# A change to a kernel

A Trainium2 kernel in Tile for eight cores. Each change is traced through the code before it is run; then its result is given, and at the end why.

## The inputs

From the reference program:

~~~python
D_MODEL = 1024
BATCH = 1
SEQ = 256
DEPTH = 2
CTX_LEN = 256
GRID_W = 64
HEAD_DIM = 64
ROPE_THETA = 10000.0
EPS = 1e-6
Q_BLOCK = 128
N_BRANCH = 4
BRANCH_WIDTH = 256
A_HEADS = 4
A_KV_HEADS = 2
B_HEADS = 4
B_Q_RANK = 256
B_KV_RANK = 128
B_NOPE = 64
B_ROPE = 32
B_V = 64
C_HEADS = 4
C_KV_HEADS = 2
WINDOW = 128
WIN_BLOCK = 128
POOL_WINDOWS = (2, 4, 8, 16)
POOL_GROUPS = 4
POOL_DIM = 64
D_FF = ((8 * D_MODEL + 3 * 256 - 1) // (3 * 256)) * 256
IN_SPLITS = (A_HEADS * HEAD_DIM, A_KV_HEADS * HEAD_DIM, A_KV_HEADS * HEAD_DIM,
             B_Q_RANK, B_KV_RANK, B_ROPE,
             C_HEADS * HEAD_DIM, C_KV_HEADS * HEAD_DIM, C_KV_HEADS * HEAD_DIM,
             POOL_GROUPS * POOL_DIM, N_BRANCH * D_MODEL)
D_IN = sum(IN_SPLITS)
kernel_name = 'hybrid_prefix_diffusion_block'
_drawn_inputs = setup_float32
def setup_float32(seed: int = 0) -> dict:
    key = jax.random.key(0)
    ks = iter(jax.random.split(key, 32))
    f32 = jnp.float32
    L = DEPTH
    def nrm(shape, fan_in):
        return jax.random.normal(next(ks), shape, f32) * fan_in ** -0.5
    def gain(shape, noise=0.02):
        return 1.0 + noise * jax.random.normal(next(ks), shape, f32)
    return {
        'x': jax.random.normal(next(ks), (BATCH, SEQ, D_MODEL), f32),
        'c': jax.random.normal(next(ks), (BATCH, D_MODEL), f32),
        'ctx': jax.random.normal(next(ks), (BATCH, CTX_LEN, D_MODEL), f32),
        'c_ctx': jax.random.normal(next(ks), (D_MODEL,), f32),
        'ada_w': nrm((L, D_MODEL, 6 * D_MODEL), D_MODEL),
        'ada_b': 0.02 * jax.random.normal(next(ks), (L, 6 * D_MODEL), f32),
        'mix_pre_g': gain((L, D_MODEL)),
        'mix_post_g': gain((L, D_MODEL)),
        'ffn_pre_g': gain((L, D_MODEL)),
        'ffn_post_g': gain((L, D_MODEL)),
        'w_in': nrm((L, D_MODEL, D_IN), D_MODEL),
        'a_qn_g': gain((L, HEAD_DIM)),
        'a_kn_g': gain((L, HEAD_DIM)),
        'b_qa_g': gain((L, B_Q_RANK)),
        'b_kva_g': gain((L, B_KV_RANK)),
        'b_w_qb': nrm((L, B_Q_RANK, B_HEADS * (B_NOPE + B_ROPE)), B_Q_RANK),
        'b_w_kvb': nrm((L, B_KV_RANK, B_HEADS * (B_NOPE + B_V)), B_KV_RANK),
        'c_sink': jax.random.normal(next(ks), (L, C_HEADS), f32),
        'd_w_pool': nrm((L, POOL_GROUPS, POOL_DIM, POOL_DIM), POOL_DIM),
        'd_scale': gain((L, POOL_GROUPS * POOL_DIM), 0.1),
        'w_branch': nrm((L, N_BRANCH, BRANCH_WIDTH, D_MODEL), BRANCH_WIDTH),
        'w_out': nrm((L, D_MODEL, D_MODEL), D_MODEL),
        'w_ffn1': nrm((L, D_MODEL, D_FF), D_MODEL),
        'w_ffn3': nrm((L, D_MODEL, D_FF), D_MODEL),
        'w_ffn2': nrm((L, D_FF, D_MODEL), D_FF),
    }
def setup_float32(seed=0):
    import zlib
    import numpy as np
    out = dict(_drawn_inputs(seed))
    spreads = {}
    factors = {'mix_pre_g': 3.89,
     'mix_post_g': 3.946,
     'ffn_pre_g': 3.545,
     'ffn_post_g': 4.506,
     'a_qn_g': 8.0,
     'a_kn_g': 8.0,
     'b_qa_g': 8.0,
     'b_kva_g': 8.0,
     'c_sink': 8.0}
    for name, (base, spread) in spreads.items():
        noise = np.random.default_rng([zlib.crc32(name.encode()), seed]).standard_normal(out[name].shape)
        drawn = base * np.exp(spread * noise) if base else spread * noise
        out[name] = jnp.asarray(drawn.astype(out[name].dtype))
    for name, factor in factors.items():
        out[name] = (out[name] * factor).astype(out[name].dtype)
    return out
def setup_inputs():
    return {k: jnp.asarray(v).astype(jnp.bfloat16) for k, v in setup_float32(0).items()}
~~~

## The kernel

This version passes the check below. Parts that the changes do not touch are left out, as marked.

~~~python
import numpy as np
import ml_dtypes
from concourse import mybir
import concourse.bass as bass
F32 = mybir.dt.float32
F16 = mybir.dt.float16
BF = mybir.dt.bfloat16
ALU = mybir.AluOpType
AF = mybir.ActivationFunctionType
AX = mybir.AxisListType
EPS = 1e-6
X, C = 0, 1
def input_shard_spec():
    ax = ("core_a", "core_b", "hbm")
    return {
        "ada_w": (None, ax, None),
        "w_ffn1": (None, None, ax),
        "w_ffn3": (None, None, ax),
        "w_ffn2": (None, ax, None),
    }
def _host_tables():
    pos = np.arange(256)
# ... lines 23 to 30 left out
    c32, s32 = rope(32)
    perf = np.zeros((8, 128, 576), np.float32)
    band = np.zeros((8, 128, 2, 128), np.float16)
    mask = np.zeros((8, 128, 256), ml_dtypes.bfloat16)
    for pid in range(8):
        s, h = pid // 4, pid % 4
        for tb, off, w in ((c64, 0, 64), (s64, 192, 64), (c32, 384, 32), (s32, 480, 32)):
            for i, t in enumerate((s, 0, 1)):
                perf[pid, :, off + i * w: off + (i + 1) * w] = tb[t * 128:(t + 1) * 128]
        win = (2, 4, 8, 16)[h]
        lo = win // 2
        hi = win - lo - 1
        B = np.zeros((256, 256))
        for i in range(256):
            a, b = max(i - lo, 0), min(i + hi + 1, 256)
            B[a:b, i] = 1.0 / (b - a)
            B[i, i] -= 1.0
        band[pid] = B[:, s * 128:(s + 1) * 128].reshape(2, 128, 128).transpose(1, 0, 2).astype(np.float16)
        q = s * 128 + np.arange(128)
        rel = np.abs(q[:, None] - pos[None]) <= 128
        mask[pid] = np.where(rel, 0.0, -1e30).astype(ml_dtypes.bfloat16)
    return perf, band, mask
def kernel(tc, ins, outs):
    nc = tc.nc
    out = outs[0]
    G8 = [list(range(8))]
    perf_np, band_np, mask_np = _host_tables()
    eye = np.eye(128)
    d_perf = nc.inline_tensor(perf_np, name="c_perf")
    d_band = nc.inline_tensor(band_np, name="c_band")
    d_mask = nc.inline_tensor(mask_np, name="c_mask")
    d_if = nc.inline_tensor(eye.astype(np.float32), name="c_eyef")
    d_ih = nc.inline_tensor(np.concatenate([eye, 0.5 * eye], 1).astype(np.float16), name="c_eyeh")
    epsr = np.zeros((128, 32))
    rem = 1024.0 * EPS
    for i in range(3):
        v = float(np.float32(rem).astype(ml_dtypes.bfloat16))
        epsr[i] = v
        rem -= v
    d_ib = nc.inline_tensor(np.concatenate([eye, np.full((128, 128), 1.0 / 1024), epsr], 1).astype(ml_dtypes.bfloat16), name="c_eyeb")
    pid = nc.partition_id()
    h_ = pid % 4
# ... lines 73 to 76 left out
    with es:
# ... lines 78 to 84 left out
        def wt(shape, dt, tag, bufs=1):
            return wp.tile(shape, dt, tag=tag, name=tag, bufs=bufs)
        def kt(shape, dt, tag, bufs=2):
            return kp.tile(shape, dt, tag=tag, name=tag, bufs=bufs)
        def ct(shape, dt, name):
            return cp.tile(shape, dt, name=name)
        def mm_ps(shape, dt=F32):
            return pmm.tile(shape, dt, tag="mm", name="mmps")
        def at_ps(shape, dt=F32):
            return pat.tile(shape, dt, tag="at", name="atps")
        def sm_ps(shape, dt=F32):
            return psm.tile(shape, dt, tag="sm", name="smps")
        V, S, T, P = nc.vector, nc.scalar, nc.tensor, nc.gpsimd
# ... lines 98 to 100 left out
        SYNC = mybir.DependencyInfo(mybir.DependencyClass.Sync, mybir.DependencyReason.DATA)
# ... lines 102 to 109 left out
        def fence(*engs):
            with ExitStack() as st:
                for e in engs:
                    i = last_on(e)
                    if i is not None:
                        st.enter_context(tc.issue_after(i))
                yield
        def hold(d, ins):
            tc.add_manual_dep(d.ins, ins.ins.name, SYNC)
            return d
        def rsq(dst, src, eps):
            p, n = dst.shape
            x = kp.tile([p, n], F32, tag=f"rsx{n}", name="rsx", bufs=2)
            t = kp.tile([p, n], F32, tag=f"rst{n}", name="rst", bufs=2)
            V.tensor_scalar(x[:], src, eps, None, ALU.add)
            V.tensor_scalar(dst.bitcast(I32), x[:].bitcast(I32), -0.5, float(0x5F1FFFF9), ALU.mult, ALU.add)
            for a, m in ((1.68191391, -0.703952253), (1.5, -0.5)):
                V.tensor_tensor(t[:], dst, dst, ALU.mult)
                V.scalar_tensor_tensor(t[:], t[:], m, x[:], ALU.mult, ALU.mult)
                V.scalar_tensor_tensor(dst, t[:], a, dst, ALU.add, ALU.mult)
        r_mA = rp.tile([128, 8, 32], F32, name="r_mA")
        r_sh = rp.tile([128, 2, 1344], F16, name="r_sh")
        r_mB = r_sh[:].rearrange("p a b -> p (a b)")[:, 0:2560].bitcast(F32).rearrange("p (a b) -> p a b", a=8)
        big = rp.tile([128, 4, 8, 256], F16, tag="big", name="big")
        r_h0 = [[big[:, 2 * i + p] for p in range(2)] for i in range(2)]
        r_h1 = [rp.tile([128, 8, 256], F16, name=f"r_h1{i}") for i in range(2)]
        zdt = [F32, F16]
        r_z1 = [[rp.tile([128, 2, 672], F32, name=f"r_z10{i}") for i in range(2)],
                [r_sh[:, i].rearrange("p (t c) -> p t c", t=2) for i in range(2)]]
        r_z2 = [[rp.tile([128, 2, 256], zdt[l], name=f"r_z2{l}{i}") for i in range(2)] for l in range(2)]
        sts = [(0, X), (0, C), (1, X)]
        r_o, r_g, r_h2, r_f = {}, {}, {}, {}
        def recv_tiles(l, st):
            k = (l, st)
            r_o[k] = rp.tile([128, 8, 64], F16, tag=f"r_o{st}", name=f"r_o{l}{st}")
            r_g[k] = rp.tile([128, 8, 128], F16, tag=f"r_g{st}", name=f"r_g{l}{st}")
            r_h2[k] = rp.tile([128, 8, 8, 32], F16, tag=f"r_h2{st}", name=f"r_h2{l}{st}")
            r_f[k] = rp.tile([128, 8, 256], F16, tag=f"r_f{st}", name=f"r_f{l}{st}")
            return [r_o[k], r_g[k], r_h2[k], r_f[k]]
        allr = [r_mA, r_sh, big, *r_h1, *r_z1[0], *[a for b in r_z2 for a in b],
                *recv_tiles(0, X), *recv_tiles(0, C)]
        ces = ExitStack()
        cc = ces.enter_context(tc.collective(replica_groups=G8, shared_outs=[a[:] for a in allr], sems=20))
        sem_i = [0]
        CC = [cc]
        def bcast(pairs, kind, pat):
            cc = CC[0]
            sem = cc.sems[sem_i[0]]
            sem_i[0] += 1
            tot = 0
            for o, i in pairs:
                tot += cc.remote_dma_broadcast_einops(o, i, remote_sem=sem, **{kind: pat})
            cc.wait_inc(sem, tot, acquire=[o for o, _ in pairs])
        cT = ct([128, 2], BF, "cT")
        dma2(out=cT[:, 0:1], in_=ins["c"][0, bass.ds(pid * 128, 128)].unsqueeze(1))
        dma(out=cT[:, 1:2], in_=ins["c_ctx"][bass.ds(pid * 128, 128)].unsqueeze(1))
        ada = [None, None]
        ada[0] = wt([128, 6144], BF, "wo")
        dma2(out=ada[0][:, 0:2048], in_=ins["ada_w"][0, :, 0:2048])
        xin = ct([64, 1024], BF, "xin")
        dma(out=xin[0:32, :], in_=ins["x"][0, bass.ds(pid * 32, 32), :])
        dma(out=xin[32:64, :], in_=ins["ctx"][0, bass.ds(pid * 32, 32), :])
        idf = ct([128, 128], F32, "idf")
        dma(out=idf[:], in_=d_if[:, :])
        idb2 = ct([128, 288], BF, "idb2")
        dma(out=idb2[:], in_=d_ib[:, :])
        idb, ones, epsr_ = idb2[:, 0:128], idb2[:, 128:256], idb2[:, 256:288]
        prA = ct([96, 128], BF, "prA")
        dma(out=prA[:], in_=ins["ada_b"].rearrange("l (a b) -> (l a) b", b=128))
        prG = ct([64, 128], BF, "prG")
        for i, n in enumerate(("mix_pre_g", "mix_post_g", "ffn_pre_g", "ffn_post_g")):
            P.dma_start(out=prG[16 * i:16 * i + 16, :], in_=ins[n].rearrange("l (a b) -> (l a) b", b=128))
        def load_w(l):
            w = {}
            wi = ins["w_in"][l].rearrange("(k p) c -> p k c", p=128)
            w["wz"] = wt([128, 8, 308], BF, "wz")
            dma(out=w["wz"][:, :, 0:84], in_=wi[:, :, bass.ds(pid * 84 + 256, 84)])
            dma(out=w["wz"][:, :, 84:116], in_=wi[:, :, bass.ds(pid * 32 + 1184, 32)])
            dma(out=w["wz"][:, :, 116:180], in_=wi[:, :, bass.ds(h_ * 64 + 1440, 64)])
            dma(out=w["wz"][:, :, 180:244], in_=wi[:, :, bass.ds(h_ * 64, 64)])
            dma(out=w["wz"][:, :, 244:308], in_=wi[:, :, bass.ds(h_ * 64 + 928, 64)])
            return w
        chain = []
        def bg(out, in_, after=None):
            d = dma(out=out, in_=in_)
            if after is not None:
                hold(d, after)
            if len(chain) >= 2:
                hold(d, chain[-2])
            chain.append(d)
            return d
        def load_wg(l, w, after=None):
            wi = ins["w_in"][l].rearrange("(k p) c -> p k c", p=128)
            w["wg"] = wt([128, 8, 512], BF, "wg")
            for q in range(2):
                bg(w["wg"][:, 4 * q:4 * q + 4, :], wi[:, 4 * q:4 * q + 4, bass.ds(pid * 512 + 1696, 512)], after)
        idh2 = ct([128, 256], F16, "idh2")
        idh, halfh = idh2[:, 0:128], idh2[:, 128:256]
        sm = {}
        def load_small():
            sm["wqb"] = ct([128, 2, 2, 96], BF, "wqb")
            for l in range(2):
                dma(out=sm["wqb"][:, l], in_=ins["b_w_qb"][l].rearrange("(k p) c -> p k c", p=128)[:, :, bass.ds(h_ * 96, 96)])
# ... lines 213 to 227 left out
        def prep(l, w):
            zd = zdt[l]
            scf = ct([128, 4], F32, f"scf{l}")
            S.copy(scf[:, 0:2], sm["sc"][:, 2 * l:2 * l + 2])
            S.copy(scf[:, 2:3], sm["sc"][:, 4 + l:5 + l])
            S.copy(scf[:, 3:4], sm["sc"][:, 6 + l:7 + l])
            w["sink"] = scf[:, 3:4]
            w["sink8"] = ct([128, 1], F32, f"sks{l}")
            S.mul(w["sink8"][:], scf[:, 3:4], 8.0)
            w["wqf"] = ct([128, 2, 96], zd, f"wqf{l}")
            for k in range(2):
                S.activation(w["wqf"][:, k, :], sm["wqb"][:, l, k, :], AF.Copy, scale=scf[:, k:k + 1])
            w["wkf"] = ct([128, 128], zd, f"wkf{l}")
            S.activation(w["wkf"][:], sm["wkv"][:, l, :], AF.Copy, scale=scf[:, 2:3])
            g3 = ct([128, 3, 64], zd, f"g3{l}")
            S.copy(g3[:, 0, :], sm["gr"][:, l, 0:64])
            S.copy(g3[:, 1:3, :], sm["gr"][:, l, 64:128].unsqueeze(1).to_broadcast([128, 2, 64]))
            w["g3"] = g3
            cs = ct([128, 3, 2, 64], zd, f"cs{l}")
            sn = ct([128, 3, 2, 64], zd, f"sn{l}")
            pc64 = perf[:, 0:192].rearrange("p (a d) -> p a d", a=3)
            ps64 = perf[:, 192:384].rearrange("p (a d) -> p a d", a=3)
            V.tensor_tensor(cs[:, :, 0, :], pc64, g3[:], ALU.mult)
            S.copy(cs[:, :, 1, :], pc64)
            for a, b in ((0, 32), (32, 0)):
                V.tensor_tensor(sn[:, :, 0, a:a + 32], ps64[:, :, a:a + 32], g3[:, :, b:b + 32], ALU.mult)
            S.copy(sn[:, :, 1, :], ps64)
            w["cs"], w["sn"] = cs, sn
            if l == 0:
                w["cs32"] = perf[:, 384:480].rearrange("p (a d) -> p a d", a=3)
                w["sn32"] = perf[:, 480:576].rearrange("p (a d) -> p a d", a=3)
            else:
                p32 = ct([128, 2, 3, 32], F16, "p32")
                S.copy(p32[:].rearrange("p a b c -> p (a b c)"), perf[:, 384:576])
                w["cs32"], w["sn32"] = p32[:, 0], p32[:, 1]
            w["wpool"] = ct([64, 64], F16, f"wpool{l}")
            V.scalar_tensor_tensor(w["wpool"][:], sm["pw"][:, l, 0, :], 0.5, sm["pw"][:, l, 1, :], ALU.mult, ALU.mult)
        def load_rest(l, w):
            w["wb"] = wt([128, 2, 512], BF, "wb")
            b_ = pid // 2
            dh_ = pid % 2
            src = ins["w_branch"][l, bass.ds(b_, 1), :, bass.ds(dh_ * 512, 512)].rearrange("a (k p) c -> p (a k) c", p=128)
            bg(w["wb"][:], src)
            w["wo"] = wt([128, 8, 1024], BF, "wo")
            so = ins["w_out"][l].rearrange("(k p) c -> p k c", p=128)
            for q in range(4):
                bg(w["wo"][:, 2 * q:2 * q + 2, :], so[:, 2 * q:2 * q + 2, :])
            w13 = wt([128, 2, 8, 352], BF, "w13")
            w["w1"] = w13[:, 0]
            w["w3"] = w13[:, 1]
            s1 = ins["w_ffn1"][l].rearrange("(k p) c -> p k c", p=128)
            s3 = ins["w_ffn3"][l].rearrange("(k p) c -> p k c", p=128)
            for q in range(2):
                bg(w["w1"][:, 4 * q:4 * q + 4, :], s1[:, 4 * q:4 * q + 4, :])
                bg(w["w3"][:, 4 * q:4 * q + 4, :], s3[:, 4 * q:4 * q + 4, :])
            w["w2"] = wt([128, 3, 1024], BF, "w2")
            bg(w["w2"][:, 0:2, :], ins["w_ffn2"][l, 0:256, :].rearrange("(k p) c -> p k c", p=128))
            bg(w["w2"][0:96, 2, :], ins["w_ffn2"][l, 256:352, :])
        W = [None, None]
        W[0] = load_w(0)
        perf = ct([128, 576], F32, "perf")
        band = ct([128, 2, 128], F16, "band")
        mask = ct([128, 256], BF, "mask")
        dma(out=idh2[:], in_=d_ih[:, :])
        dma(out=perf[:], in_=d_perf[bass.ds(pid, 1), :, :].rearrange("a p c -> (a p) c"))
# ... lines 293 to 296 left out
        S.activation(th[:], cf[:], AF.Tanh, scale=0.5)
        sl = ct([128, 2], F32, "sl")
        V.tensor_scalar(sl[:], th[:], 0.5, 0.5, ALU.mult, ALU.add)
        V.tensor_tensor(sl[:], sl[:], cf[:], ALU.mult)
        shl = ct([128, 2, 2], F16, "shl")
        V.tensor_copy(shl[:, 0, :], sl[:])
        V.tensor_tensor(shl[:, 1, :], sl[:], shl[:, 0, :], ALU.subtract)
        mods = [ct([128, 48, 2], F32, f"mods{l}") for l in range(2)]
        def ada_mm(aw, lo, n, dst):
            ps = mm_ps([128, n, 2, 2])
            for i in range(n):
                T.matmul(ps[:, i].rearrange("p a b -> p (a b)"), lhsT=aw[:, (lo + i) * 128:(lo + i + 1) * 128],
                         rhs=shl[:].rearrange("p a b -> p (a b)"), start=True, stop=True)
            V.tensor_copy(dst, ps[:, :, 0, :])
            V.tensor_tensor(dst, dst, ps[:, :, 1, :], ALU.add)
        mA = ct([128, 16, 2], F32, "mA")
        ada_mm(ada[0], 0, 16, mA[:])
        bcast([(r_mA[:], mA[:].rearrange("p a b -> p (a b)"))], "repeat", "R p f -> S p R f")
        pcA = ct([128, 96], F32, "pcA")
        pcG = ct([128, 64], F32, "pcG")
        pp = sm_ps([128, 160], BF)
        T.transpose(pp[:, 0:96], prA[:], idb[0:96, 0:96])
        T.transpose(pp[:, 96:160], prG[:], idb[0:64, 0:64])
        S.copy(pcA[:], pp[:, 0:96])
        S.copy(pcG[:], pp[:, 96:160])
        xf = kt([64, 1024], F32, "fs", 1)
        ss0 = ct([64, 1], F32, "ss0")
        S.activation(xf[:], xin[:], AF.Square, accum_out=ss0[:])
        rr0 = ct([64, 1], F32, "rr0")
        rsq(rr0[:], ss0[:], 1024 * EPS)
        V.tensor_scalar(rr0[:], rr0[:], 32.0, None, ALU.mult)
        V.tensor_scalar(xf[:], xin[:], rr0[:, 0:1], None, ALU.mult)
        xn = kt([128, 2, 8, 32], F32, "t1", 1)
        xT = [ct([128, 8, 32], F32, f"xT{i}") for i in range(2)]
        xps = mm_ps([128, 8, 64])
        for k in range(8):
            T.transpose(xps[:, k, :], xf[:, k * 128:(k + 1) * 128], idf[0:64, 0:64])
        for st in range(2):
            V.tensor_copy(xn[:, st], xps[:, :, st * 32:st * 32 + 32])
        xps = mm_ps([128, 8, 64], BF)
        for k in range(8):
            T.transpose(xps[:, k, :], xin[:, k * 128:(k + 1) * 128], idb[0:64, 0:64])
        for st in range(2):
            S.copy(xT[st][:], xps[:, :, st * 32:st * 32 + 32])
        def mod_sum(dst, rbuf, l, lo, n, off):
            V.tensor_reduce(dst, rbuf[:, :, off:off + 2 * n].rearrange("p r f -> p f r"), AX.X, ALU.add)
            V.tensor_tensor(mods[l][:, lo:lo + n, :], mods[l][:, lo:lo + n, :],
                            pcA[:, 48 * l + lo:48 * l + lo + n].unsqueeze(2).to_broadcast([128, n, 2]), ALU.add)
        def fl(l, lo, n):
            return mods[l][:, lo:lo + n, :].rearrange("p a b -> p (a b)")
        mod_sum(fl(0, 0, 16), r_mA, 0, 0, 16, 0)
        par = [dict(), dict()]
        def mkpar(l, name, modi, gi, plus1):
            t = ct([128, 8, 2], F32, f"{name}{l}")
            g = pcG[:, 16 * gi + 8 * l:16 * gi + 8 * l + 8].unsqueeze(2).to_broadcast([128, 8, 2])
            m = mods[l][:, modi * 8:modi * 8 + 8, :]
            if plus1:
                V.tensor_scalar(t[:], m, 1.0, None, ALU.add)
                V.tensor_tensor(t[:], t[:], g, ALU.mult)
            else:
                V.tensor_tensor(t[:], m, g, ALU.mult)
            par[l][name] = t
        mkpar(0, "a1", 1, 0, True)
        def bk(t, st):
            return t[:, :, st:st + 1].to_broadcast([128, 8, 32])
        for st in (C, X):
            hf = kt([128, 8, 32], F32, "hf", 1)
            V.tensor_tensor(hf[:], xn[:, st], bk(par[0]["a1"], st), ALU.mult)
            V.tensor_tensor(hf[:], hf[:], bk(mods[0][:, 0:8, :], st), ALU.add)
            hs = kt([128, 2, 8, 32], F16, "hs0", 1)
            V.tensor_copy(hs[:, 0], hf[:])
            V.tensor_tensor(hs[:, 1], hf[:], hs[:, 0], ALU.subtract)
            for p in range(2):
                bcast([(r_h0[st][p], hs[:, p])], "repeat", "R p k t -> S p k (R t)")
        def mods_rest():
            mB = ct([128, 80, 2], F32, "mB")
            ada_mm(ada[0], 16, 32, mB[:, 0:32])
            ada_mm(ada[1], 0, 24, mB[:, 32:56])
            ada_mm(ada[1], 24, 24, mB[:, 56:80])
            bcast([(r_mB, mB[:].rearrange("p a b -> p (a b)"))], "repeat", "R p f -> S p R f")
        def mods_sum():
            mod_sum(fl(0, 16, 32), r_mB, 0, 16, 32, 0)
            mod_sum(fl(1, 0, 48), r_mB, 1, 0, 48, 64)
            mkpar(0, "ga1", 2, 1, False)
            mkpar(0, "a2", 4, 2, True)
            mkpar(0, "ga2", 5, 3, False)
            mkpar(1, "a1", 1, 0, True)
            mkpar(1, "ga1", 2, 1, False)
            mkpar(1, "a2", 4, 2, True)
            mkpar(1, "ga2", 5, 3, False)
        KV = {}
        def z_phase(l, st):
            w = W[l]["wz"]
            full = (l == 0 or st == X)
            npass = 2 if l == 0 else 1
            def hT(sl, p, k):
                return r_h0[st][p][:, k, sl] if l == 0 else r_h1[st][:, k, sl]
            zs1 = kt([128, 2, 84], zdt[l], f"zs1{l}")
            zs2 = kt([128, 2, 32], zdt[l], f"zs2{l}")
            for t in range(2):
                ps = mm_ps([128, 116])
                for p in range(npass):
                    for k in range(8):
                        T.matmul(ps[:], lhsT=hT(slice(128 * t, 128 * t + 128), p, k), rhs=w[:, k, 0:116],
                                 start=(p == 0 and k == 0), stop=(p == npass - 1 and k == 7))
                e1 = S.copy(zs1[:, t, :], ps[:, 0:84])
                e2 = V.tensor_copy(zs2[:, t, :], ps[:, 84:116])
            bcast([(r_z1[l][st][:, :, :], zs1[:]), (r_z2[l][st][:], zs2[:])], "repeat", "R p t c -> S p t (R c)")
            qk = kt([128, 3, 2, 64], zdt[l], f"qk{l}")
            ss = kt([128, 8], F32, "ss")
            u = None
            if full:
                junk = kt([128, 256], F32, "junk", 1)
                ps = mm_ps([128, 128])
                for p in range(npass):
                    for k in range(8):
                        T.matmul(ps[:], lhsT=hT(bass.ds(s_ * 128, 128), p, k), rhs=w[:, k, 180:308],
                                 start=(p == 0 and k == 0), stop=(p == npass - 1 and k == 7))
                S.copy(qk[:, 0].rearrange("p a d -> p (a d)"), ps[:])
                S.activation(junk[:, 0:64], ps[:, 0:64], AF.Square, scale=0.125, accum_out=ss[:, 0:1])
                u = kt([128, 2, 64], F16, "u")
                ps = mm_ps([128, 2, 64])
                for t in range(2):
                    for k in range(8):
                        T.matmul(ps[:, t, :], lhsT=hT(slice(128 * t, 128 * t + 128), 0, k), rhs=w[:, k, 116:180],
                                 start=(k == 0), stop=(k == 7))
                S.copy(u[:].rearrange("p a c -> p (a c)"), ps[:].rearrange("p a c -> p (a c)"))
            else:
                V.memset(ss[:, 0:4], 1.0)
            return dict(u=u, qk=qk, full=full, ss=ss, act=e1, dve=e2)
        def rope(out, t, cs, sn, tmp):
# ... lines 428 to 431 left out
            V.tensor_tensor(out, t, tmp, ALU.add)
        def post(l, st, z):
            w = W[l]
            zd = zdt[l]
# ... lines 436 to 505 left out
            KV[(l, st)] = dict(qkT=qkT, qkbT=qkbT, v=[v[0], [vb[:, t, :] for t in range(2)], v[1]], u=z["u"])
        def attn(l, st):
            w = W[l]
            me = KV[(l, st)]
            srcs = [KV[(l, C)]] + ([me] if st == X else [])
            nk = 2 * len(srcs)
            os_ = kt([128, 8, 64], F16, "os")
            S_, st_, pb_, pT_ = [], [], [], []
            for b in (0, 2, 1):
                ps = at_ps([128, nk * 128])
                S_.append((b, ps))
                for i, kvs in enumerate(srcs):
                    o = ps[:, i * 256:(i + 1) * 256]
                    if b == 1:
                        lh, rh = me["qkbT"][:, 0, :], kvs["qkbT"][:, 1:3, :]
                    else:
                        r0 = 0 if b == 0 else 64
                        lh, rh = me["qkT"][r0:r0 + 64, 0, :], kvs["qkT"][r0:r0 + 64, 1:3, :]
                    msk = (b == 2 and i == 1)
                    T.matmul(o, lhsT=lh, rhs=rh.rearrange("p a b -> p (a b)"), start=True, stop=not msk, skip_group_check=True)
                    if msk:
                        T.matmul(o, lhsT=idb, rhs=mask[:], start=False, stop=True, skip_group_check=True)
            dp = mm_ps([64, 128])
            for t in range(2):
                T.matmul(dp[:], lhsT=me["u"][:, t, :], rhs=band[:, t, :], start=(t == 0), stop=(t == 1))
            for b, ps in S_:
                sc = 96 ** -0.5 if b == 1 else 0.125
                stt = kt([128, 4], F32, "ast", 6)
                st_.append(stt)
                V.reduce_max(stt[:, 0:1], ps[:], axis=AX.X)
                if b == 2:
                    V.tensor_scalar(stt[:, 0:1], stt[:, 0:1], w["sink8"][:, 0:1], -sc, ALU.max, ALU.mult)
                else:
                    V.tensor_scalar(stt[:, 0:1], stt[:, 0:1], -sc, None, ALU.mult)
                pb = kt([128, 512], F16, "pb", 3)
                pb_.append(pb)
                S.activation(pb[:, 0:nk * 128], ps[:], AF.Exp, bias=stt[:, 0:1], scale=sc, accum_out=stt[:, 1:2])
                if b == 2:
                    S.activation(stt[:, 2:3], w["sink"], AF.Exp, bias=stt[:, 0:1])
            dT = kt([64, 128], F16, "dT")
            V.tensor_copy(dT[:], dp[:])
            po = sm_ps([128, 4, 64])
            for n, (b, ps) in enumerate(S_):
                pt = mm_ps([128, nk, 128], F16)
                for i in range(nk):
                    T.transpose(pt[:, i, :], pb_[n][:, i * 128:(i + 1) * 128], idh)
                pT = kt([128, 4, 128], F16, "pT", 3)
                V.tensor_copy(pT[:, 0:nk], pt[:])
                pT_.append(pT)
                stt = st_[n]
                if b == 2:
                    V.tensor_tensor(stt[:, 1:2], stt[:, 1:2], stt[:, 2:3], ALU.add)
                V.reciprocal(stt[:, 3:4], stt[:, 1:2])
            T.matmul(po[:, 3, :], lhsT=dT[:], rhs=w["wpool"][:], start=True, stop=True)
            V.tensor_copy(os_[:, 6:8, :], po[:, 3, :].unsqueeze(1).to_broadcast([128, 2, 64]))
            for n, (b, ps) in enumerate(S_):
                for i in range(nk):
                    T.matmul(po[:, b, :], lhsT=pT_[n][:, i, :], rhs=srcs[i // 2]["v"][b][i % 2], start=(i == 0), stop=(i == nk - 1))
                V.tensor_scalar(os_[:, 2 * b:2 * b + 2, :], po[:, b, :].unsqueeze(1).to_broadcast([128, 2, 64]), st_[n][:, 3:4], 0.5, ALU.mult, ALU.mult)
            bcast([(r_o[(l, st)][:], os_[:])], "rearrange", "R p S f -> S p R f")
        pf_act, pf_dve = [], []
        def gates(l, st, jj, gt=None):
            wg = W[l]["wg"]
            if gt is None:
                gt = kt([128, 4, 256], F16, "gt")
            ps = mm_ps([128, 2, 256])
            for j2 in range(2):
                j = jj * 2 + j2
                for k in range(8):
                    rh = r_h0[st][0][:, k, :] if l == 0 else r_h1[st][:, k, :]
                    T.matmul(ps[:, j2, :], lhsT=wg[:, k, j * 128:(j + 1) * 128], rhs=rh, start=(k == 0), stop=(k == 7))
            S.activation(gt[:, jj * 2:jj * 2 + 2, :].rearrange("p a b -> p (a b)"), ps[:].rearrange("p a b -> p (a b)"), AF.Tanh, scale=0.5)
            return gt
        def merge(l, st, gt):
            wb = W[l]["wb"]
            ob = r_o[(l, st)]
            ps = at_ps([128, 2, 256], F16)
            for s in range(2):
                for ft in range(2):
                    T.transpose(ps[:, ft, s * 128:(s + 1) * 128],
                                ob[:, 4 * s + 2 * ft:4 * s + 2 * ft + 2, :].rearrange("p a b -> p (a b)"), idh)
            oT = kt([128, 2, 256], F16, "oT", 1)
            V.tensor_copy(oT[:], ps[:])
            gs = kt([128, 8, 4, 32], F16, "gs", 1)
            for jj in range(2):
                ps = mm_ps([128, 2, 256])
                for j2 in range(2):
                    j = jj * 2 + j2
                    for ft in range(2):
                        T.matmul(ps[:, j2, :], lhsT=wb[:, ft, j * 128:(j + 1) * 128], rhs=oT[:, ft, :], start=(ft == 0), stop=(ft == 1))
                for j2 in range(2):
                    j = jj * 2 + j2
                    V.scalar_tensor_tensor(gs[:, :, j, :], gt[:, j, :].rearrange("p (s t) -> p s t", s=8), 1.0,
                                           ps[:, j2, :].rearrange("p (s t) -> p s t", s=8), ALU.add, ALU.mult)
            bcast([(r_g[(l, st)][:], gs[:].rearrange("p s j t -> p s (j t)"))], "rearrange", "R p S f -> S p R f")
        def mean_r(src, tag):
            sq = kt([128, 8, 32], BF, "sqm")
            S.activation(sq[:].rearrange("p a b -> p (a b)"), src.rearrange("p a b -> p (a b)"), AF.Square)
            ms = sm_ps([128, 32])
            T.matmul(ms[:], lhsT=ones, rhs=epsr_, start=True, stop=False)
            for k in range(8):
                T.matmul(ms[:], lhsT=ones, rhs=sq[:, k, :], start=False, stop=(k == 7))
            y = kt([128, 32], F32, "rmy")
            t = kt([128, 32], F32, "rmt")
            q = kt([128, 32], F32, "rmq")
            V.tensor_scalar(y[:].bitcast(I32), ms[:].bitcast(I32), -0.5, float(0x5F3759DF), ALU.mult, ALU.add)
            V.tensor_tensor(t[:], y[:], y[:], ALU.mult)
            V.tensor_tensor(t[:], t[:], ms[:], ALU.mult)
            V.tensor_scalar(q[:], t[:], 0.37524673, -1.25158872, ALU.mult, ALU.add)
            V.tensor_tensor(q[:], q[:], t[:], ALU.mult)
            V.scalar_tensor_tensor(q[:], q[:], 1.87634282, y[:], ALU.add, ALU.mult)
            return q[:].unsqueeze(1).to_broadcast([128, 8, 32])
        def upd(l, st, y, ga):
            r = mean_r(y, "y")
            t = kt([128, 8, 32], F32, "upd")
            V.tensor_tensor(t[:], y, bk(par[l][ga], st), ALU.mult)
            V.tensor_tensor(t[:], t[:], r, ALU.mult)
            V.tensor_tensor(xT[st][:], xT[st][:], t[:], ALU.add)
        def nextn(l, st, a, shi, rbuf, tokmajor=False):
            t = kt([128, 8, 32], F32, "upd")
            r = mean_r(xT[st][:], "x")
            V.tensor_tensor(t[:], xT[st][:], bk(par[l][a], st), ALU.mult)
            V.tensor_tensor(t[:], t[:], r, ALU.mult)
            hs = kt([128, 8, 32], F16, "hs")
            V.tensor_tensor(hs[:], t[:], bk(mods[l][:, shi * 8:shi * 8 + 8, :], st), ALU.add)
            if tokmajor:
                bcast([(rbuf[:], hs[:])], "repeat", "R p k t -> S p k (R t)")
            else:
                bcast([(rbuf[:].rearrange("p r k t -> p r (k t)"), hs[:].rearrange("p k t -> p (k t)"))], "repeat", "R p f -> S p R f")
        def wout(l, st):
            wo = W[l]["wo"]
            gb = r_g[(l, st)]
            t1 = kt([128, 4, 128], F32, "t1", 1)
            V.tensor_tensor(t1[:], gb[:, 0:4, :], gb[:, 4:8, :], ALU.add)
            g = kt([128, 8, 32], F16, "g")
            gv = g[:].rearrange("p (d j) t -> p d (j t)", d=2)
            V.tensor_tensor(gv, t1[:, 0:2, :], t1[:, 2:4, :], ALU.add)
            ps = mm_ps([128, 8, 32])
            for m in range(8):
                for k in range(8):
                    T.matmul(ps[:, m, :], lhsT=wo[:, k, m * 128:(m + 1) * 128], rhs=g[:, k, :], start=(k == 0), stop=(k == 7))
            upd(l, st, ps[:], "ga1")
            nextn(l, st, "a2", 3, r_h2[(l, st)])
        def ffn_up(l, st):
            w = W[l]
            h2 = r_h2[(l, st)]
            u = kt([128, 3, 256], F16, "uu", 2)
            for j in range(3):
                m = 128 if j < 2 else 96
                ps = at_ps([128, 2, 256])
                for i, wn in enumerate(("w1", "w3")):
                    for k in range(8):
                        T.matmul(ps[0:m, i, :], lhsT=w[wn][:, k, j * 128:j * 128 + m], rhs=h2[:, :, k, :], start=(k == 0), stop=(k == 7))
                t = kt([128, 256], F16, "ft")
                pf_act.append(S.activation(t[0:m], ps[0:m, 0, :], AF.Tanh, scale=0.5))
                v = kt([128, 256], F32, "fv", 1)
                pf_dve.append(V.scalar_tensor_tensor(v[0:m], t[0:m], 1.0, ps[0:m, 0, :], ALU.add, ALU.mult))
                V.tensor_tensor(u[0:m, j, :], v[0:m], ps[0:m, 1, :], ALU.mult)
            return u
        def ffn_down(l, st, u):
            w = W[l]
            fs = kt([128, 8, 8, 32], F16, "fs", 1)
            pss = [mm_ps([128, 2, 256]) for _ in range(4)]
            def part(m, ks):
                for k in ks:
                    kk = 128 if k < 2 else 96
                    T.matmul(pss[m // 2][:, m % 2, :], lhsT=w["w2"][0:kk, k, m * 128:(m + 1) * 128], rhs=u[0:kk, k, :],
                             start=(k == 0 and m % 2 == 0), stop=(k == 2 and m % 2 == 1), skip_group_check=True)
            for m in range(8):
                part(m, (0, 1))
            for mm in range(4):
                part(2 * mm, (2,))
                part(2 * mm + 1, (2,))
                o = fs[:, :, 2 * mm:2 * mm + 2, :].rearrange("p s m t -> p m s t")
                i_ = pss[mm][:].rearrange("p m (s t) -> p m s t", s=8)
                if mm % 2 == 0:
                    S.copy(o, i_)
                else:
                    V.tensor_copy(o, i_)
            bcast([(r_f[(l, st)][:], fs[:].rearrange("p s m t -> p s (m t)"))], "rearrange", "R p S f -> S p R f")
        def ffn_tail(l, st):
            fb = r_f[(l, st)]
            ps = mm_ps([128, 8, 32])
            for r in range(8):
                T.matmul(ps[:].rearrange("p a b -> p (a b)"), lhsT=halfh, rhs=fb[:, r, :], start=(r == 0), stop=(r == 7))
            upd(l, st, ps[:], "ga2")
            if l == 0:
                nextn(1, st, "a1", 0, r_h1[st], True)
        zc = z_phase(0, C)
        zx = z_phase(0, X)
        load_wg(0, W[0], zx["act"])
        hold(dma(out=band[:], in_=d_band[bass.ds(pid, 1), :, :, :].rearrange("a p t c -> (a p) t c")), zx["act"])
        dma(out=mask[:], in_=d_mask[bass.ds(pid, 1), :, :].rearrange("a p c -> (a p) c"))
        for q in range(2):
            bg(ada[0][:, 2048 + 2048 * q:4096 + 2048 * q], ins["ada_w"][0, :, 2048 + 2048 * q:4096 + 2048 * q])
        ada[1] = wt([128, 6144], BF, "w13")
        for q in range(3):
            bg(ada[1][:, 2048 * q:2048 * q + 2048], ins["ada_w"][1, :, 2048 * q:2048 * q + 2048])
        with tc.issue_after(zc["act"].ins), tc.issue_after(zc["dve"].ins):
            prep(0, W[0])
        gc = gates(0, C, 0)
        post(0, C, zc)
        gates(0, C, 1, gc)
        post(0, X, zx)
        gx = gates(0, X, 0)
        attn(0, C)
        gates(0, X, 1, gx)
        attn(0, X)
        load_rest(0, W[0])
        with fence(T, V, P):
            mods_rest()
        with fence(T, V):
            merge(0, C, gc)
        with fence(T, V):
            merge(0, X, gx)
        mods_sum()
        wout(0, C)
        wout(0, X)
        W[1] = load_w(1)
        load_wg(1, W[1])
        uc = ffn_up(0, C)
        ffn_down(0, C, uc)
        ux = ffn_up(0, X)
        load_rest(1, W[1])
        with fence(T):
            ffn_tail(0, C)
        with fence(T):
            ffn_down(0, X, ux)
        with tc.issue_after(pf_act[0].ins), tc.issue_after(pf_dve[0].ins):
            prep(1, W[1])
        zc = z_phase(1, C)
        post(1, C, zc)
        ffn_tail(0, X)
        zx = z_phase(1, X)
        gx = gates(1, X, 0)
        gates(1, X, 1, gx)
        post(1, X, zx)
        ces.close()
        r_fb = rp.tile([32, 2, 8, 512], BF, tag="big", name="r_fin")
        r_fin = [r_fb[:, i] for i in range(2)]
        CC[0] = es.enter_context(tc.collective(replica_groups=G8, shared_outs=[a[:] for a in recv_tiles(1, X) + [r_fb]], sems=6))
        sem_i[0] = 0
        attn(1, X)
        merge(1, X, gx)
        wout(1, X)
        ux = ffn_up(1, X)
        ffn_down(1, X, ux)
        fb = r_f[(1, X)]
        ps = mm_ps([128, 8, 32])
        for r in range(8):
            T.matmul(ps[:].rearrange("p a b -> p (a b)"), lhsT=halfh, rhs=fb[:, r, :], start=(r == 0), stop=(r == 7))
        r = mean_r(ps[:], "y")
        t = kt([128, 8, 32], F32, "upd")
        V.tensor_tensor(t[:], ps[:], bk(par[1]["ga2"], X), ALU.mult)
        xb = kt([128, 8, 32], BF, "xb", 1)
        xo = kt([32, 2, 512], BF, "latT0", 1)
        for i in range(2):
            sl = slice(4 * i, 4 * i + 4)
            V.tensor_tensor(t[:, sl], t[:, sl], r[:, sl], ALU.mult)
            V.tensor_tensor(xb[:, sl], xT[X][:, sl], t[:, sl], ALU.add)
            ps = at_ps([32, 4, 128], BF)
            for k in range(4):
                T.transpose(ps[:, k, :], xb[:, 4 * i + k, :], idb)
            S.copy(xo[:, i, :], ps[:].rearrange("p a b -> p (a b)"))
            bcast([(r_fin[i], xo[:, i, :])], "repeat", "R p f -> S p R f")
            dma(out=out[0].rearrange("(r p) c -> p r c", p=32)[:, :, 512 * i:512 * i + 512], in_=r_fin[i])
~~~

## The check

Each version is built for the chip and then run in the instruction-level simulator with its race detector on. The run must end, and the outputs must be finite and agree with the reference within bounds. A version can fail by a data race, a semaphore race, a deadlock, NaN or inf, wrong values, a read of memory that it has not written, or a refusal by the build. The simulator fills memory that was never written with NaN and refuses most reads of bytes that still belong to an earlier tile. Tile gives a tile its slot at its first write; tiles of one tag take their slots in the order in which the code first writes them, while other ready work may be reordered; a deadlock over slots is found when the kernel is built.

## Change 1, to the kernel above

~~~diff
--- before.py
+++ after.py
@@ -61,7 +61,7 @@
     d_mask = nc.inline_tensor(mask_np, name="c_mask")
     d_if = nc.inline_tensor(eye.astype(np.float32), name="c_eyef")
     d_ih = nc.inline_tensor(np.concatenate([eye, 0.5 * eye], 1).astype(np.float16), name="c_eyeh")
-    epsr = np.zeros((128, 32))
+    epsr = np.zeros((128, 64))
     rem = 1024.0 * EPS
     for i in range(3):
         v = float(np.float32(rem).astype(ml_dtypes.bfloat16))
@@ -166,14 +166,14 @@
         ada = [None, None]
         ada[0] = wt([128, 6144], BF, "wo")
         dma2(out=ada[0][:, 0:2048], in_=ins["ada_w"][0, :, 0:2048])
-        xin = ct([64, 1024], BF, "xin")
+        xin = kt([64, 1024], BF, "gt")
         dma(out=xin[0:32, :], in_=ins["x"][0, bass.ds(pid * 32, 32), :])
         dma(out=xin[32:64, :], in_=ins["ctx"][0, bass.ds(pid * 32, 32), :])
         idf = ct([128, 128], F32, "idf")
         dma(out=idf[:], in_=d_if[:, :])
-        idb2 = ct([128, 288], BF, "idb2")
+        idb2 = ct([128, 320], BF, "idb2")
         dma(out=idb2[:], in_=d_ib[:, :])
-        idb, ones, epsr_ = idb2[:, 0:128], idb2[:, 128:256], idb2[:, 256:288]
+        idb, ones, epsr_ = idb2[:, 0:128], idb2[:, 128:256], idb2[:, 256:320]
         prA = ct([96, 128], BF, "prA")
         dma(out=prA[:], in_=ins["ada_b"].rearrange("l (a b) -> (l a) b", b=128))
         prG = ct([64, 128], BF, "prG")
@@ -270,18 +270,19 @@
             bg(w["wb"][:], src)
             w["wo"] = wt([128, 8, 1024], BF, "wo")
             so = ins["w_out"][l].rearrange("(k p) c -> p k c", p=128)
-            for q in range(4):
-                bg(w["wo"][:, 2 * q:2 * q + 2, :], so[:, 2 * q:2 * q + 2, :])
+            for q in range(8):
+                bg(w["wo"][:, q, :], so[:, q, :])
             w13 = wt([128, 2, 8, 352], BF, "w13")
             w["w1"] = w13[:, 0]
             w["w3"] = w13[:, 1]
             s1 = ins["w_ffn1"][l].rearrange("(k p) c -> p k c", p=128)
             s3 = ins["w_ffn3"][l].rearrange("(k p) c -> p k c", p=128)
+            for q in range(4):
+                bg(w["w1"][:, 2 * q:2 * q + 2, :], s1[:, 2 * q:2 * q + 2, :])
+                bg(w["w3"][:, 2 * q:2 * q + 2, :], s3[:, 2 * q:2 * q + 2, :])
+            w["w2"] = wt([128, 3, 1024], BF, "w2")
             for q in range(2):
-                bg(w["w1"][:, 4 * q:4 * q + 4, :], s1[:, 4 * q:4 * q + 4, :])
-                bg(w["w3"][:, 4 * q:4 * q + 4, :], s3[:, 4 * q:4 * q + 4, :])
-            w["w2"] = wt([128, 3, 1024], BF, "w2")
-            bg(w["w2"][:, 0:2, :], ins["w_ffn2"][l, 0:256, :].rearrange("(k p) c -> p k c", p=128))
+                bg(w["w2"][:, q, :], ins["w_ffn2"][l, 128 * q:128 * q + 128, :])
             bg(w["w2"][0:96, 2, :], ins["w_ffn2"][l, 256:352, :])
         W = [None, None]
         W[0] = load_w(0)
@@ -326,8 +327,8 @@
         rsq(rr0[:], ss0[:], 1024 * EPS)
         V.tensor_scalar(rr0[:], rr0[:], 32.0, None, ALU.mult)
         V.tensor_scalar(xf[:], xin[:], rr0[:, 0:1], None, ALU.mult)
-        xn = kt([128, 2, 8, 32], F32, "t1", 1)
-        xT = [ct([128, 8, 32], F32, f"xT{i}") for i in range(2)]
+        xn = kt([128, 2, 8, 32], F32, "gs", 1)
+        xall = ct([128, 8, 2, 32], F32, "xall")
         xps = mm_ps([128, 8, 64])
         for k in range(8):
             T.transpose(xps[:, k, :], xf[:, k * 128:(k + 1) * 128], idf[0:64, 0:64])
@@ -336,8 +337,7 @@
         xps = mm_ps([128, 8, 64], BF)
         for k in range(8):
             T.transpose(xps[:, k, :], xin[:, k * 128:(k + 1) * 128], idb[0:64, 0:64])
-        for st in range(2):
-            S.copy(xT[st][:], xps[:, :, st * 32:st * 32 + 32])
+        S.copy(xall[:].rearrange("p k s t -> p (k s t)"), xps[:].rearrange("p k t -> p (k t)"))
         def mod_sum(dst, rbuf, l, lo, n, off):
             V.tensor_reduce(dst, rbuf[:, :, off:off + 2 * n].rearrange("p r f -> p f r"), AX.X, ALU.add)
             V.tensor_tensor(mods[l][:, lo:lo + n, :], mods[l][:, lo:lo + n, :],
@@ -357,13 +357,18 @@
                 V.tensor_tensor(t[:], m, g, ALU.mult)
             par[l][name] = t
         mkpar(0, "a1", 1, 0, True)
+        BOTH = (X, C)
+        def xv(sts):
+            return xall[:] if sts == BOTH else xall[:, :, sts, :]
         def bk(t, st):
+            if st == BOTH:
+                return t.unsqueeze(3).to_broadcast([128, 8, 2, 32])
             return t[:, :, st:st + 1].to_broadcast([128, 8, 32])
         for st in (C, X):
-            hf = kt([128, 8, 32], F32, "hf", 1)
-            V.tensor_tensor(hf[:], xn[:, st], bk(par[0]["a1"], st), ALU.mult)
+            hf = kt([128, 8, 32], F32, "updB", 1)
+            V.tensor_tensor(hf[:], xn[:, st], bk(par[0]["a1"][:], st), ALU.mult)
             V.tensor_tensor(hf[:], hf[:], bk(mods[0][:, 0:8, :], st), ALU.add)
-            hs = kt([128, 2, 8, 32], F16, "hs0", 1)
+            hs = kt([128, 2, 8, 32], F16, "g64", 1)
             V.tensor_copy(hs[:, 0], hf[:])
             V.tensor_tensor(hs[:, 1], hf[:], hs[:, 0], ALU.subtract)
             for p in range(2):
@@ -598,54 +603,73 @@
                     V.scalar_tensor_tensor(gs[:, :, j, :], gt[:, j, :].rearrange("p (s t) -> p s t", s=8), 1.0,
                                            ps[:, j2, :].rearrange("p (s t) -> p s t", s=8), ALU.add, ALU.mult)
             bcast([(r_g[(l, st)][:], gs[:].rearrange("p s j t -> p s (j t)"))], "rearrange", "R p S f -> S p R f")
-        def mean_r(src, tag):
-            sq = kt([128, 8, 32], BF, "sqm")
-            S.activation(sq[:].rearrange("p a b -> p (a b)"), src.rearrange("p a b -> p (a b)"), AF.Square)
-            ms = sm_ps([128, 32])
-            T.matmul(ms[:], lhsT=ones, rhs=epsr_, start=True, stop=False)
+        def mean_r(src):
+            n = 1
+            for d in src.shape[2:]:
+                n *= d
+            sq = kt([128, 8, n], BF, f"sqm{n}", 2 if n == 32 else 1)
+            sqv = sq[:] if len(src.shape) == 3 else sq[:].rearrange("p k (s t) -> p k s t", s=2)
+            S.activation(sqv, src, AF.Square)
+            ms = sm_ps([128, n])
+            T.matmul(ms[:], lhsT=ones, rhs=epsr_[:, 0:n], start=True, stop=False)
             for k in range(8):
                 T.matmul(ms[:], lhsT=ones, rhs=sq[:, k, :], start=False, stop=(k == 7))
-            y = kt([128, 32], F32, "rmy")
-            t = kt([128, 32], F32, "rmt")
-            q = kt([128, 32], F32, "rmq")
+            y = kt([128, n], F32, f"rmy{n}", 2 if n == 32 else 1)
+            t = kt([128, n], F32, f"rmt{n}", 2 if n == 32 else 1)
+            q = kt([128, n], F32, f"rmq{n}", 2 if n == 32 else 1)
             V.tensor_scalar(y[:].bitcast(I32), ms[:].bitcast(I32), -0.5, float(0x5F3759DF), ALU.mult, ALU.add)
             V.tensor_tensor(t[:], y[:], y[:], ALU.mult)
             V.tensor_tensor(t[:], t[:], ms[:], ALU.mult)
             V.tensor_scalar(q[:], t[:], 0.37524673, -1.25158872, ALU.mult, ALU.add)
             V.tensor_tensor(q[:], q[:], t[:], ALU.mult)
             V.scalar_tensor_tensor(q[:], q[:], 1.87634282, y[:], ALU.add, ALU.mult)
-            return q[:].unsqueeze(1).to_broadcast([128, 8, 32])
-        def upd(l, st, y, ga):
-            r = mean_r(y, "y")
-            t = kt([128, 8, 32], F32, "upd")
-            V.tensor_tensor(t[:], y, bk(par[l][ga], st), ALU.mult)
-            V.tensor_tensor(t[:], t[:], r, ALU.mult)
-            V.tensor_tensor(xT[st][:], xT[st][:], t[:], ALU.add)
-        def nextn(l, st, a, shi, rbuf, tokmajor=False):
-            t = kt([128, 8, 32], F32, "upd")
-            r = mean_r(xT[st][:], "x")
-            V.tensor_tensor(t[:], xT[st][:], bk(par[l][a], st), ALU.mult)
-            V.tensor_tensor(t[:], t[:], r, ALU.mult)
-            hs = kt([128, 8, 32], F16, "hs")
-            V.tensor_tensor(hs[:], t[:], bk(mods[l][:, shi * 8:shi * 8 + 8, :], st), ALU.add)
-            if tokmajor:
-                bcast([(rbuf[:], hs[:])], "repeat", "R p k t -> S p k (R t)")
-            else:
-                bcast([(rbuf[:].rearrange("p r k t -> p r (k t)"), hs[:].rearrange("p k t -> p (k t)"))], "repeat", "R p f -> S p R f")
-        def wout(l, st):
+            if len(src.shape) == 3:
+                return q[:].unsqueeze(1).to_broadcast([128, 8, 32])
+            return q[:].rearrange("p (s t) -> p s t", s=2).unsqueeze(1).to_broadcast([128, 8, 2, 32])
+        def upd_tile(sts):
+            t = kt([128, 8, 64 if sts == BOTH else 32], F32, "updB" if sts == BOTH else "upd", 1 if sts == BOTH else 2)
+            return t[:].rearrange("p k (s t) -> p k s t", s=2) if sts == BOTH else t[:]
+        def upd(l, sts, y, ga):
+            r = mean_r(y)
+            t = upd_tile(sts)
+            V.tensor_tensor(t, y, bk(par[l][ga][:], sts), ALU.mult)
+            V.tensor_tensor(t, t, r, ALU.mult)
+            V.tensor_tensor(xv(sts), xv(sts), t, ALU.add)
+        def nextn(l, sts, a, shi, tokmajor=False):
+            t = upd_tile(sts)
+            r = mean_r(xv(sts))
+            V.tensor_tensor(t, xv(sts), bk(par[l][a][:], sts), ALU.mult)
+            V.tensor_tensor(t, t, r, ALU.mult)
+            sh = mods[l][:, shi * 8:shi * 8 + 8, :]
+            hs = kt([128, 2, 8, 32], F16, "hs", 2)
+            order = (C, X) if sts == BOTH else (sts,)
+            for st in order:
+                ti = t[:, :, st, :] if sts == BOTH else t
+                V.tensor_tensor(hs[:, st], ti, bk(sh, st), ALU.add)
+                if tokmajor:
+                    bcast([(r_h1[st][:], hs[:, st])], "repeat", "R p k t -> S p k (R t)")
+                else:
+                    bcast([(r_h2[(l, st)][:].rearrange("p r k t -> p r (k t)"), hs[:, st].rearrange("p k t -> p (k t)"))], "repeat", "R p f -> S p R f")
+        def wout(l, sts):
             wo = W[l]["wo"]
-            gb = r_g[(l, st)]
-            t1 = kt([128, 4, 128], F32, "t1", 1)
-            V.tensor_tensor(t1[:], gb[:, 0:4, :], gb[:, 4:8, :], ALU.add)
-            g = kt([128, 8, 32], F16, "g")
-            gv = g[:].rearrange("p (d j) t -> p d (j t)", d=2)
-            V.tensor_tensor(gv, t1[:, 0:2, :], t1[:, 2:4, :], ALU.add)
-            ps = mm_ps([128, 8, 32])
+            order = (C, X) if sts == BOTH else (sts,)
+            n = 32 * len(order)
+            g = kt([128, 8, n], F16, f"g{n}", 1)
+            for st in order:
+                gb = r_g[(l, st)]
+                t1 = kt([128, 4, 128], F16, "t1g", 1)
+                V.tensor_tensor(t1[:], gb[:, 0:4, :], gb[:, 4:8, :], ALU.add)
+                off = 32 * st if sts == BOTH else 0
+                gv = g[:, :, off:off + 32].rearrange("p (d j) t -> p d j t", d=2)
+                V.tensor_tensor(gv, t1[:, 0:2, :].rearrange("p d (j t) -> p d j t", t=32),
+                                t1[:, 2:4, :].rearrange("p d (j t) -> p d j t", t=32), ALU.add)
+            ps = mm_ps([128, 8, n])
             for m in range(8):
                 for k in range(8):
                     T.matmul(ps[:, m, :], lhsT=wo[:, k, m * 128:(m + 1) * 128], rhs=g[:, k, :], start=(k == 0), stop=(k == 7))
-            upd(l, st, ps[:], "ga1")
-            nextn(l, st, "a2", 3, r_h2[(l, st)])
+            y = ps[:].rearrange("p k (s t) -> p k s t", s=2) if sts == BOTH else ps[:]
+            upd(l, sts, y, "ga1")
+            nextn(l, sts, "a2", 3)
         def ffn_up(l, st):
             w = W[l]
             h2 = r_h2[(l, st)]
@@ -683,14 +707,15 @@
                 else:
                     V.tensor_copy(o, i_)
             bcast([(r_f[(l, st)][:], fs[:].rearrange("p s m t -> p s (m t)"))], "rearrange", "R p S f -> S p R f")
-        def ffn_tail(l, st):
+        def tail_sum(l, st):
             fb = r_f[(l, st)]
             ps = mm_ps([128, 8, 32])
             for r in range(8):
                 T.matmul(ps[:].rearrange("p a b -> p (a b)"), lhsT=halfh, rhs=fb[:, r, :], start=(r == 0), stop=(r == 7))
+            return ps
+        def ffn_tail(l, st, ps):
             upd(l, st, ps[:], "ga2")
-            if l == 0:
-                nextn(1, st, "a1", 0, r_h1[st], True)
+            nextn(1, st, "a1", 0, True)
         zc = z_phase(0, C)
         zx = z_phase(0, X)
         load_wg(0, W[0], zx["act"])
@@ -703,24 +728,23 @@
             bg(ada[1][:, 2048 * q:2048 * q + 2048], ins["ada_w"][1, :, 2048 * q:2048 * q + 2048])
         with tc.issue_after(zc["act"].ins), tc.issue_after(zc["dve"].ins):
             prep(0, W[0])
+        post(0, C, zc)
         gc = gates(0, C, 0)
-        post(0, C, zc)
+        post(0, X, zx)
         gates(0, C, 1, gc)
-        post(0, X, zx)
-        gx = gates(0, X, 0)
+        load_rest(0, W[0])
         attn(0, C)
-        gates(0, X, 1, gx)
-        attn(0, X)
-        load_rest(0, W[0])
         with fence(T, V, P):
             mods_rest()
+        gx = gates(0, X, 0)
+        attn(0, X)
+        gates(0, X, 1, gx)
         with fence(T, V):
             merge(0, C, gc)
+        mods_sum()
         with fence(T, V):
             merge(0, X, gx)
-        mods_sum()
-        wout(0, C)
-        wout(0, X)
+        wout(0, BOTH)
         W[1] = load_w(1)
         load_wg(1, W[1])
         uc = ffn_up(0, C)
@@ -728,14 +752,15 @@
         ux = ffn_up(0, X)
         load_rest(1, W[1])
         with fence(T):
-            ffn_tail(0, C)
+            pc_ = tail_sum(0, C)
         with fence(T):
             ffn_down(0, X, ux)
+        ffn_tail(0, C, pc_)
         with tc.issue_after(pf_act[0].ins), tc.issue_after(pf_dve[0].ins):
             prep(1, W[1])
         zc = z_phase(1, C)
         post(1, C, zc)
-        ffn_tail(0, X)
+        ffn_tail(0, X, tail_sum(0, X))
         zx = z_phase(1, X)
         gx = gates(1, X, 0)
         gates(1, X, 1, gx)
@@ -754,15 +779,15 @@
         ps = mm_ps([128, 8, 32])
         for r in range(8):
             T.matmul(ps[:].rearrange("p a b -> p (a b)"), lhsT=halfh, rhs=fb[:, r, :], start=(r == 0), stop=(r == 7))
-        r = mean_r(ps[:], "y")
+        r = mean_r(ps[:])
         t = kt([128, 8, 32], F32, "upd")
-        V.tensor_tensor(t[:], ps[:], bk(par[1]["ga2"], X), ALU.mult)
+        V.tensor_tensor(t[:], ps[:], bk(par[1]["ga2"][:], X), ALU.mult)
         xb = kt([128, 8, 32], BF, "xb", 1)
         xo = kt([32, 2, 512], BF, "latT0", 1)
         for i in range(2):
             sl = slice(4 * i, 4 * i + 4)
             V.tensor_tensor(t[:, sl], t[:, sl], r[:, sl], ALU.mult)
-            V.tensor_tensor(xb[:, sl], xT[X][:, sl], t[:, sl], ALU.add)
+            V.tensor_tensor(xb[:, sl], xall[:, sl, X, :], t[:, sl], ALU.add)
             ps = at_ps([32, 4, 128], BF)
             for k in range(4):
                 T.transpose(ps[:, k, :], xb[:, 4 * i + k, :], idb)
~~~

### Trace

1. Hunks in order.
   - `epsr` widens from 32 to 64 columns.
   - `xin` moves to tag "gt". `idb2` becomes 320 columns, and `epsr_` covers 256:320.
   - `load_rest` splits its DMAs: 8 for wo, 4+4 for w1/w3, 2+1 for w2.
   - `xn` moves to "gs". `xT[2]` becomes `xall` [128,8,2,32], filled by one ScalarE copy.
   - `xv` and `BOTH` appear, and `bk` gains a `BOTH` branch. `hf` takes "updB" and the early `hs` takes "g64".
   - `mean_r`, `upd`, `nextn` and `wout` take one stream or both.
   - `ffn_tail` splits into `tail_sum` and `ffn_tail`.
   - Layer 0 is reordered: posts, gates, `load_rest`, `mods_rest`, `mods_sum`.
   - The tail reads `xall[:, sl, X, :]`.

2. Constants. 128+128+64 = 320 matches the concatenation. `epsr[i] = v` fills whole rows, so all 64 columns hold eps. With `ones` at 1/1024, every column of `ms` starts at EPS, and `epsr_[:, 0:n]` is written for n = 32 and n = 64.

3. Does `xin` in "gt" collide with the gates?
   - `xin` is 1024×2 = 2048 B; gt is 4×256×2 = 2048 B; there are two slots.
   - First writes run xin, gc, gx, then layer 1's gx. gc takes the second slot, and gx takes xin's.
   - xin's readers are the Square, the `xf` scaling and the bf16 transposes. None depends on a gate, so its release precedes gx without a cycle.
   - Layer 1's gx takes the slot of gc, whose last reader is `merge(0, C, gc)`.

4. The other reused tags, each with one slot.
   - "gs": xn is 2·8·32·4 = 2048 B and gs is 8·4·32·2 = 2048 B. xn's last read is the X trip of the `hf` loop, which does not need merge.
   - "updB": hf C, hf X, upd's t, nextn's t. nextn calls `upd_tile` before `mean_r`, but the slot is taken at the first write, `V.tensor_tensor(t, xv(sts), ...)`, after upd's last read in the add into `xall`. That add needs only upd's own t, so nothing waits in a circle.
   - "g64": two hs tiles of 1024 B, then g of 8·64·2 = 1024 B. The hs broadcasts finish independently of wout.
   - sqm64 and rm*64: upd's r is read before nextn's mean needs its slot, because that mean reads the updated `xall`.
   - bufs agree between all uses of each tag; "upd" is 2 in both of its places.

5. Layout of `xall`. `xps` is [128,8,64] with column st*32+t, and "p (k t)" equals "p (k s t)" for s = st. `xall[:, k, 0, :]` is X and `[:, k, 1, :]` is C, matching X=0, C=1.

6. `wout(0, BOTH)` by hand.
   - n = 64. C goes first with off = 32, then X with off = 0.
   - For each stream, t1 index r holds r + (r+4), then t1[0:2] + t1[2:4]. `gv` gives chunk d*4+j, which is the old order.
   - `ps` is 8·64·4 = 2048 B, exactly one bank. The groups for m = 0..7 run one after another; each start clears bits, not data, and earlier m groups are complete.
   - The t1 buffer is now F16, as are its inputs. That adds one rounding near 2^-11 ahead of a g that is F16 already.

7. Shapes in `upd`.
   - y is ps viewed [128,8,2,32].
   - `bk` gives [128,8,2]→[128,8,2,32] with step 0 last. r is [128,2,32] broadcast over k.
   - Only y is in PSUM in the first product, and only `ms` in the mean's second product, so the one-PSUM-input limit in the Trainium skill's PSUM page holds.
   - Patterns have at most three free dims, and (k s) or (s t) fold together.
   - `src.shape[2:]` gives 64 or 32. `0 == (0, 1)` is False, so single streams take the 3-D path.

8. `nextn`. For C then X, `hs[:, st]` is written and broadcast into `r_h2[(l, st)]`, or into `r_h1[st]` when tokmajor. The unwritten half of hs in a single-stream call is never read.

9. Do the collective's semaphores still suffice? mA 1, h0 4, z 2 make 7; attn C 8, mB 9, attn X 10, merges 12, h2 14, f C 15, f X 16, h1 C 17, z C 18, h1 X 19, z X 20. Twenty of twenty, each used once. The second collective uses o, g, h2, f and two fins = 6.

10. Does `load_rest(0)` before `attn(0, C)` make a ring?
    - wo's slot waits for ada[0]'s release, and w13's for ada[1]'s, both by `mods_rest`.
    - `mods_rest` is fenced behind the last T, V and P instructions of attn(0,C), and attn C reads no tile from `load_rest`.
    - ada[1]'s DMAs stand earlier in `chain` than wb, and every chain link points backwards, so there is no ring.
    - `last_on` is unseen; its use here only points to earlier instructions.

11. r_mB aliases r_sh, which `z_phase(1, ·)` overwrites remotely. `mods_sum` reads it before merge(0,X), hence before wout, FFN and layer 1. A peer's layer-1 send requires r_f contributions from every core, made after this core's `mods_sum` fed its wout.

12. `pc_ = tail_sum(0, C)` stays in an "mm" bank while `ffn_down(0, X)` opens four more.
    - The count in pmm is left out, and ffn_down alone opens four in written order.
    - With exactly four, `pss[3]` can wait for pc_'s readers: the Square and the `ga2` product in `ffn_tail`. They are written later, but need neither ffn_down's results nor an mm tile; mean_r takes "sm".
    - The fence orders only ffn_down's T instructions after tail_sum's. The ready readers can go ahead on ScalarE and VectorE, since ffn_down's copies are not ready. No cycle is shown.

13. DMA splits. wo rows q = 0..7, w1/w3 pairs 0:2..6:8, w2 chunks 0 and 1 from rows 0:128 and 128:256 plus 96 rows at 256:352: every byte later read is written.

14. Space. Removed: xin 2048, t1 2048, hf 1024, hs0 1024, g 1024. Added: idb2 64, t1g 1024, updB 2048, g64 1024, g32 512, hs 1024, sqm64 1024, rm*64 768. Net is +320 B; the total cannot be formed from the printed lines, and the growth is small.

15. `mods_sum` fills `par[0]["ga1"]` and "a2" before wout; `ffn_tail` uses ga2 of layer 0 and a1 of layer 1, both made there. The tail reads `xall[:, sl, X, :]`, updated by `wout(1, X)`.

16. Weighing. No fault was found. The riskiest new access is the PSUM tile held across ffn_down in step 12. `upd(l, st, ps[:], "ga2")` closes it, being free to run ahead. A pass is forecast, with the remaining doubt on slot scheduling.

Verdict before the run: it passes the check (chance of passing: 79 in 100).

### Result

The version passed the check.

## Why change 1 passed

A near version was refused by the build:

~~~text
AssertionError: In a pool, same tags must have the same bufs, align_bytes and offset, but bufs 2 != 1 or align_bytes 32 != 32 or offset None != None for upd
~~~

From that version to this one (the hunks that bear on the fault; 6 others are left out):

~~~diff
--- before.py
+++ after.py
@@ -628,5 +628,5 @@
             return q[:].rearrange("p (s t) -> p s t", s=2).unsqueeze(1).to_broadcast([128, 8, 2, 32])
         def upd_tile(sts):
-            t = kt([128, 8, 64 if sts == BOTH else 32], F32, "updB" if sts == BOTH else "upd", 1)
+            t = kt([128, 8, 64 if sts == BOTH else 32], F32, "updB" if sts == BOTH else "upd", 1 if sts == BOTH else 2)
             return t[:].rearrange("p k (s t) -> p k s t", s=2) if sts == BOTH else t[:]
         def upd(l, sts, y, ga):
~~~

The near version broke at pool-tag agreement. The message states the rule: within a pool, all tiles of one tag must declare the same bufs. Tag "upd" is requested twice: by `upd_tile` for a single stream, and by the tail's `t = kt([128, 8, 32], F32, "upd")`, which takes `kt`'s default `bufs=2`. The near version's `upd_tile` passed 1 for both tags, hence "bufs 2 != 1 ... for upd". Here `1 if sts == BOTH else 2` gives "upd" 2 at both places and keeps "updB" at 1, matching `hf = kt([128, 8, 32], F32, "updB", 1)`.

The other tiles moved onto shared tags also agree: `xin` takes "gt" at the default 2, as `gates` does; `xn` takes "gs" at 1, as `merge` does; the early `hs` takes "g64" at 1, as `f"g{n}", 1` does in `wout`. The sqm, rmy, rmt and rmq tags each have one call site with bufs fixed by n, so they cannot clash in this version.

The slots themselves turn over: each earlier tenant's readers (the transposes of `xin`, the `hf` loop on `xn`) do not depend on the later tenant, so the build found no deadlock.

On a chip. No chip run of this version is shown, and a pass in the simulator leaves that open.

The trace in hindsight. The forecast was right. Step 4 decided it: "bufs agree between all uses of each tag; "upd" is 2 in both of its places" is exactly the near version's fault, closed. Recounted: semaphores 1+4+2 = 7, then 8, 9, 10, 12, 14, 15, 16, 17, 18, 19, 20; second collective 1+1+1+1+2 = 6; space −7168 against +7488, net +320 B. Step 10 touched the unseen `last_on`, and step 12 rested on an unprinted bank count for pmm. The pass settles both doubts for the build and the simulator: no slot deadlock with `pc_` held across `ffn_down`, and no ring from the early `load_rest`.

To carry over. When a change moves tiles onto existing tags or parametrises a tag's bufs, list every request of each tag, default arguments included, and check that bufs agree; then check that the earlier tenant's readers do not need the later tenant.
